# A change to a kernel

A Trainium2 kernel in raw Bass. Each change is traced through the code before it is run; then its result is given, and at the end why.

## The inputs

From the reference program:

~~~python
D_MODEL = 1024
BATCH = 1
SEQ = 4096
DEPTH = 1
HEAD_DIM = 64
SB_WIDTH = D_MODEL // 2
SB_HEADS = SB_WIDTH // HEAD_DIM
LRU_WIDTH = D_MODEL // 4
LRU_BLOCKS = LRU_WIDTH // HEAD_DIM
XA_WIDTH = D_MODEL // 4
XA_HEADS = XA_WIDTH // HEAD_DIM
D_MIX = SB_WIDTH + LRU_WIDTH + XA_WIDTH
N_MEM = 256
CONV_WIDTH = 4
LRU_C = 8.0
Q_BLOCK = 128
EPS = 1e-6
IN_SPLITS = (SB_WIDTH, SB_WIDTH, SB_WIDTH, SB_WIDTH, LRU_WIDTH, LRU_WIDTH, XA_WIDTH, XA_WIDTH)
D_IN = 4 * SB_WIDTH + 2 * LRU_WIDTH + 2 * XA_WIDTH
kernel_name = 'hymba_style_stickbreak_rglru_memxattn'
_drawn_inputs = setup_inputs
def setup_inputs(seed: int = 0) -> dict:
    key = jax.random.key(seed)
    ks = jax.random.split(key, 20)
    f32 = jnp.float32
    def gain(k, shape):
        return 1.0 + 0.02 * jax.random.normal(k, shape, f32)
    u = jax.random.uniform(ks[12], (DEPTH, LRU_WIDTH), f32, minval=0.9, maxval=0.999)
    a0 = u ** (1.0 / LRU_C)
    return {
        'x': jax.random.normal(ks[0], (BATCH, SEQ, D_MODEL), f32),
        'mem': jax.random.normal(ks[1], (BATCH, N_MEM, D_MODEL), f32),
        'norm_g': gain(ks[2], (DEPTH, D_MODEL)),
        'w_in': jax.random.normal(ks[3], (DEPTH, D_MODEL, D_IN), f32) * D_MODEL ** -0.5,
        'sb_q_g': gain(ks[4], (DEPTH, HEAD_DIM)),
        'sb_k_g': gain(ks[5], (DEPTH, HEAD_DIM)),
        'conv_w': jax.random.normal(ks[6], (DEPTH, CONV_WIDTH, LRU_WIDTH), f32) * CONV_WIDTH ** -0.5,
        'conv_b': 0.01 * jax.random.normal(ks[7], (DEPTH, LRU_WIDTH), f32),
        'w_rg': jax.random.normal(ks[8], (DEPTH, LRU_BLOCKS, HEAD_DIM, HEAD_DIM), f32) * HEAD_DIM ** -0.5,
        'b_rg': 0.01 * jax.random.normal(ks[9], (DEPTH, LRU_WIDTH), f32),
        'w_ig': jax.random.normal(ks[10], (DEPTH, LRU_BLOCKS, HEAD_DIM, HEAD_DIM), f32) * HEAD_DIM ** -0.5,
        'b_ig': 0.01 * jax.random.normal(ks[11], (DEPTH, LRU_WIDTH), f32),
        'lru_lambda': jnp.log(a0) - jnp.log1p(-a0),
        'xa_q_g': gain(ks[13], (DEPTH, HEAD_DIM)),
        'xa_k_g': gain(ks[14], (DEPTH, HEAD_DIM)),
        'mem_g': gain(ks[15], (DEPTH, D_MODEL)),
        'w_mem_kv': jax.random.normal(ks[16], (DEPTH, D_MODEL, 2 * XA_WIDTH), f32) * D_MODEL ** -0.5,
        'w_out': jax.random.normal(ks[17], (DEPTH, D_MIX, D_MODEL), f32) * D_MIX ** -0.5,
    }
def setup_inputs(seed=0):
    import zlib
    import numpy as np
    out = dict(_drawn_inputs(seed))
    spreads = {}
    factors = {'norm_g': 5.681,
     'sb_q_g': 8.0,
     'sb_k_g': 8.0,
     'conv_b': 12.635,
     'b_rg': 64.0,
     'b_ig': 64.0,
     'xa_q_g': 8.0,
     'xa_k_g': 8.0,
     'mem_g': 8.0}
    for name, (base, spread) in spreads.items():
        noise = np.random.default_rng([zlib.crc32(name.encode()), seed]).standard_normal(out[name].shape)
        drawn = base * np.exp(spread * noise) if base else spread * noise
        out[name] = __import__('jax').numpy.asarray(drawn.astype(out[name].dtype))
    for name, factor in factors.items():
        out[name] = (out[name] * factor).astype(out[name].dtype)
    return out
~~~

## The kernel

This version passes the check below. Parts that the changes do not touch are left out, as marked.

~~~python
from contextlib import ExitStack
import numpy as np
import concourse.bass as bass
from concourse import mybir
F32 = mybir.dt.float32
F16 = mybir.dt.float16
BF16 = mybir.dt.bfloat16
I32 = mybir.dt.int32
U32 = mybir.dt.uint32
ALU = mybir.AluOpType
ACT = mybir.ActivationFunctionType
AX = mybir.AxisListType
RMAX = bass.bass_isa.ReduceOp.max
P = 128
EPS = 1e-6
TOP = 2.0 ** 14
XTOP = 2.0 ** 10
WTOP = 2.0 ** 14
VDOWN = 2.0 ** -20
# ... lines 20 to 22 left out
def hybrid_layer(nc, x, x_turned, mem, w_in_g, w_out_g, w_kv_v, per_partition, gain_rows, gate_blocks, out):
    S, D = x.shape[1], x.shape[2]
    NT = S // P
    KD = D // P
    GC = 512
    HD = 64
    HS = D // 2 // HD
    HX = D // 4 // HD
    NM = mem.shape[1]
    MT = NM // P
    LW = D // 4
    LH = LW // P
    TAPS = 4
    KT = 2
# ... lines 37 to 40 left out
    HB = HS // 2
    G_Q, G_K, G_V, G_SG, G_LRU, G_XA = range(6)
    ORDER = [G_Q, G_K, G_XA, G_LRU, G_SG, G_V]
    OC = D // GC
# ... lines 45 to 54 left out
    with ctx:
# ... lines 56 to 70 left out
        probs = fail_g[:, at:at + HX * NM].rearrange("p (h m) -> p h m", m=NM)
        at += HX * NM
        v_back = fail_g[:, at:at + 2 * GC].bitcast(F16).rearrange("p (b a n) -> p b a n", b=2, a=2)
        xy = sb("xy", [P, D])
        x_t32 = sb("x_t32", [P, KD, P])
        ones = sb("ones", [P, P])
        x_hi = sb("x_hi", [P, KD, P], F16)
        x_lo = sb("x_lo", [P, KD, P], F16)
# ... lines 79 to 86 left out
        v_sb = sb("v_sb", [P, 2, 2, GC], F16)
# ... lines 88 to 91 left out
        turned = sb("turned", [P, 2, 2 * HB, P], F16)
        squares = turned[:, 0, :, :].rearrange("p c t -> p (c t)").bitcast(F32)
# ... lines 94 to 104 left out
        halves = spare[:, 0:D].bitcast(F16).rearrange("p (a c) -> p a c", a=2)
# ... lines 106 to 109 left out
        ident = sb("ident", [P, P])
# ... lines 111 to 123 left out
        gain_exp = few(2)
# ... lines 125 to 129 left out
        mhalf_c = few(1)
# ... lines 131 to 145 left out
        unscale = sb("unscale", [P, 8])
# ... lines 147 to 150 left out
        ss_x = few(1)
        rs_x = few(1)
# ... lines 153 to 165 left out
        y_exp = few(1)
        y_inv = few(1)
        y_top = few(1)
        y_un = sb("y_un", [P, 2, OC])
# ... lines 170 to 175 left out
        wo_stage = wo_slots.bitcast(F32).rearrange("p (s n) -> p s n", n=GC)
# ... lines 177 to 184 left out
        take_waste = take[:, :, :].rearrange("p h s -> p (h s)").bitcast(BF16)[:, 0:D]
        gains = gate[:, 0, 0:4 * HD].rearrange("p (g d) -> p g d", d=HD)
        first_halves = gate[:, 1, :].bitcast(F16).rearrange("p (a c) -> p a c", a=2)
        first_xq_halves = xc[:, :, :].rearrange("p h t -> p (h t)").bitcast(F16).rearrange("p (a c) -> p a c", a=2)
        sum_waste = k_t[:, :, :, :, :].rearrange("p b a c t -> p (b a c t)").bitcast(BF16)
        mk_raw = y_hi[:, :, :].rearrange("p k t -> p (k t)").bitcast(F32)
        mk_squares = y_lo[:, :, :].rearrange("p k t -> p (k t)").bitcast(F32)
        out_diag = mk_squares[:, 0:2 * P].rearrange("p (c t) -> p c t", t=P)
        bank = [ctx.enter_context(nc.psum_tensor(f"bank{i}", [P, GC], F32)) for i in range(8)]
        PROJ = bank[0:2]
        SCORE = bank[2:4]
        TURN = bank[4:6]
        SMALL = bank[6]
# ... lines 198 to 206 left out
        proj_done = [sem(f"proj_done{c}") for c in range(6)]
        out_done = [sem(f"out_done{c}") for c in range(OC)]
        qk_turned = sem("qk_turned")
        w_turned = sem("w_turned")
        p_turned = sem("p_turned")
        y_turned = sem("y_turned")
        x_loaded = sem("x_loaded")
# ... lines 214 to 224 left out
        ident_moved = sem("ident_moved")
# ... lines 226 to 240 left out
        fail_ones = sem("fail_ones")
# ... lines 242 to 247 left out
        m_kv_sq = sem("m_kv_sq")
# ... lines 249 to 255 left out
        def have(eng, signal, tile, each=1, short=0, ahead_of_loop=False):
            if not isinstance(tile, int) or tile >= 0:
                eng.wait_ge(signal, each * (tile + 1) - short)
                if ahead_of_loop or (not isinstance(tile, int) and eng.engine.name in alone):
                    eng.sem_inc(passed, 1)
        def have_dma(eng, signal, tile):
            have(eng, signal, tile, 16)
# ... lines 263 to 268 left out
        def diagonal_of(tile):
            return tanh_l[:, 0, :] if isinstance(tile, int) and tile < 2 else rs_diag
        def have_turned(eng, signal, tile):
            have(eng, signal, tile, 32)
# ... lines 273 to 326 left out
        def _(sp):
# ... lines 328 to 355 left out
            def turn(dst, src, signal):
                sp.dma_start(dst, src, transpose=True).then_inc(signal, 16)
# ... lines 358 to 361 left out
            def body(n, p):
                X, A, B, C = stages(n)
# ... lines 364 to 392 left out
                if X and not (isinstance(n, int) and n < 0):
# ... lines 394 to 397 left out
                    sp.dma_start(x_t32[:, :, :], x_turned[n + 1]).then_inc(xt_loaded, 16)
                if isinstance(n, int) and n == 0:
# ... lines 400 to 404 left out
# ... lines 405 to 410 stand in the diff
                    have_dma(sp, kept["q"], n - 1)
                    have(sp, s["xa_scores"], n - 1)
                    for part, signal in ((0, s["qk_high"]), (1, s["qk_low"])):
# ... lines 414 to 417 left out
                        turn(xq_t[:, part], xq_half, qk_turned)
# ... lines 419 to 430 stand in the diff
                    if isinstance(n, int) and n == 0:
                        sp.wait_ge(fail_ones, 1)
# ... lines 433 to 435 left out
                    sp.dma_start(v_back[HALF:P, p, :, :], v_sb[0:HALF, p, :, :]).then_inc(v_back_old, 16)
                    sp.dma_start(v_back[0:HALF, q, :, :], v_sb[HALF:P, p, :, :]).then_inc(v_back_new, 16)
# ... lines 438 to 459 left out
        def _(pool):
# ... lines 461 to 487 left out
            def lru_rate():
# ... lines 489 to 507 left out
                pool.tensor_tensor(rate[:, :], tiny[:, 4, :], tiny[:, 5, :], ALU.add).then_inc(lam_made, 1)
            def body(n, p):
                X, A, B, C = stages(n)
                first = isinstance(n, int) and n == 0
                last, after, end = near_end(n)
                def mask(d):
                    have(pool, s["sig"], n - d)
# ... lines 515 to 522 stand in the diff
                    if isinstance(n, int) and n == 1:
                        pool.wait_ge(masks_copied, 32)
                    mask(1)
                if A:
# ... lines 527 to 533 left out
                    pool.tensor_scalar(rs[:, :], ss[:, :], 1.0 / HD, EPS, ALU.mult, ALU.add).then_inc(s["rs_mid"], 1)
# ... lines 535 to 539 left out
                if B:
# ... lines 541 to 558 stand in the diff
                    pool.memset(k_t[:, 0, :, :, 0:HALF], 0.0).then_inc(zeroed, 1)
                    pool.wait_ge(m_kv, MT)
# ... lines 561 to 563 left out
                    pool.memset(fail[:, :, HW:SEG], 1.0).then_inc(fail_ones, 1)
# ... lines 565 to 568 left out
        def _(act):
# ... lines 570 to 578 left out
            def memory_values(m):
                at = slice(m * HX * HD, (m + 1) * HX * HD)
                act.wait_ge(m_kv, m + 1)
                act.wait_ge(m_rs, 1)
                row = rs_m[:, m:m + 1]
                act.activation(mv_raw[m], SCORE[m][:, HX * HD:2 * HX * HD], ACT.Copy, scale=row)
                act.activation(mk_raw[:, at], SCORE[m][:, 0:HX * HD], ACT.Copy, scale=row)
                act.activation(mk_squares[:, at], SCORE[m][:, 0:HX * HD], ACT.Square, scale=row).then_inc(m_kv_sq, 1)
# ... lines 587 to 596 left out
            def out_sum(c):
                loaded = 16 * STAGE[:c].count(STAGE[c])
                act.wait_ge(stage_loaded[STAGE[c]], loaded + (16 if c == 6 else 32))
                if c == 6:
                    act.wait_ge(w_lo, highs(4))
                for i, ks in enumerate((slice(0, 4), slice(4, 6), slice(6, KD))):
                    act.wait_ge(w_sum, 6 + OUT_SUMS * (c - 6) + i)
                    n_sum = (ks.stop - ks.start) * GC
                    act.activation(wo_waste[:, 0:n_sum], staged_out(c, ks).rearrange("p k n -> p (k n)"), ACT.Abs,
                                   accum_out=out_rows[:, c - 6, i:i + 1]).then_inc(w_sum, 1)
# ... lines 607 to 626 left out
            def body(n, p):
                X, A, B, C = stages(n)
# ... lines 629 to 631 left out
                def sigmoids(d):
                    have(act, s["scores"], n - d)
                    for odd in range(2):
                        z = SCORE[odd][:, :].rearrange("p (h s) -> p h s", s=HW)
                        act.activation(fail[:, odd::2, 0:HW], z, ACT.Sigmoid, scale=past_scale[:, 0:1])
                        last = act.activation(take[:, odd::2, :], z, ACT.Sigmoid, scale=near_scale[:, 0:1])
                    last.then_inc(s["sig"], 1)
                def weights_high(d):
                    have(act, s["w"], n - d)
# ... lines 641 to 660 stand in the diff
                    have(act, s["qk_low"], n - 1)
                    act.activation(q_raw[:, :, :], PROJ[0][:, :].rearrange("p (h d) -> p h d", d=HD), ACT.Copy,
                                   scale=unscale[:, G_Q:G_Q + 1])
                    act.activation(squares, PROJ[0][:, :], ACT.Square, scale=unscale[:, G_Q:G_Q + 1]
                                   ).then_inc(s["q_read"], 1)
                if first:
                    chunk_sum(3)
                    chunk_high(2)
# ... lines 669 to 676 stand in the diff
                    have(act, proj_done[1], n)
# ... lines 678 to 682 left out
                if first:
# ... lines 684 to 692 stand in the diff
# ... lines 693 to 699 left out
                if first:
# ... lines 701 to 711 stand in the diff
                    if isinstance(n, int) and n == 1:
# ... lines 713 to 717 left out
                    last.then_inc(s["gates_read"], 1)
# ... lines 719 to 728 left out
                    for h in range(HX):
# ... lines 730 to 742 stand in the diff
                    have(act, proj_done[3], n)
                    u = unscale[:, G_LRU:G_LRU + 1]
# ... lines 745 to 750 stand in the diff
                    for raw, half in zip((q_raw, k_raw, xq_raw), halves_of_heads(n, 0)):
# ... lines 752 to 762 stand in the diff
                    act.activation(beta[:, :, :], beta[:, :, :], ACT.Sqrt).then_inc(s["beta_done"], 1)
                if A:
                    have(act, proj_done[4], n)
                    have_dma(act, kept["gate"], n - 1)
                    act.activation(gate[:, p, 0:GC], PROJ[0][:, :], ACT.Sigmoid, scale=unscale[:, G_SG:G_SG + 1]
# ... lines 768 to 778 stand in the diff
                    have(act, s["w_low"], n - 1)
                    sigmoids(0)
                if A:
# ... lines 782 to 786 left out
                    have_dma(act, kept["v"], n - 1)
# ... lines 788 to 798 stand in the diff
                    if A:
# ... lines 800 to 806 stand in the diff
            act.dma_start(ident_flat, ident_rows).then_inc(ident_moved, 16)
            act.wait_ge(ident_moved, 16)
            flat = ident_flat.rearrange("r c -> (r c)")[0:P * P].rearrange("(p j) -> p j", j=P)
            act.dma_start(ident[:, :], flat).then_inc(ident_moved, 16)
# ... lines 811 to 828 left out
        def _(dve):
# ... lines 830 to 833 left out
            def w_next(ins):
                w_count[0] += 1
                ins.then_inc(w_step, 1)
                dve.wait_ge(w_step, w_count[0])
# ... lines 838 to 884 left out
            def chunk_low(c, part=None):
                dve.wait_ge(w_factor, min(c, 6) + 1)
                for i, ks in enumerate(pieces(c)):
                    if part not in (None, i):
                        continue
                    dve.wait_ge(w_hi, highs(c) - len(pieces(c)) + i + 1)
                    factor = g_scaled[:, c % 2, i:i + 1] if c < 6 else out_factor[:, c - 6:c - 5]
                    dve.scalar_tensor_tensor(pair_of(c, 1, ks), staged(c, ks), factor, pair_of(c, 0, ks),
                                             ALU.mult, ALU.subtract).then_inc(w_lo, 1)
            def out_rows_top():
                dve.wait_ge(w_sum, 6 + OC * OUT_SUMS)
                w_next(dve.tensor_reduce(gain_top[:, :], out_rows[:, :, :], AX.X, ALU.max))
                for c in range(OC):
                    last = dve.tensor_scalar(out_diag[:, c, :], ident[:, :], gain_top[:, c:c + 1], None, ALU.mult)
                last.then_inc(w_top, 1)
            def out_chunk_factors():
                dve.wait_ge(w_wide, 7)
                w_next(dve.tensor_reduce(gain_top[:, :], TURN[1][:, 0:OC * P].rearrange("p (c t) -> p c t", t=P),
                                         AX.X, ALU.max))
                w_next(dve.tensor_scalar(gain_exp[:, :], gain_top[:, :], 1e-30, None, ALU.max))
                w_next(dve.tensor_scalar(gain_exp[:, :].bitcast(U32), gain_exp[:, :].bitcast(U32), EXPONENT, None,
                                         ALU.bitwise_and))
                dve.tensor_scalar(unscale[:, 6:6 + OC], gain_exp[:, :], 1.0 / TOP, None, ALU.mult)
                w_next(dve.reciprocal(gain_top[:, :], gain_exp[:, :]))
                dve.tensor_scalar(out_factor[:, :], gain_top[:, :], TOP, None, ALU.mult).then_inc(w_factor, 1)
            def memory_turned(m):
# ... lines 911 to 916 left out
            def memory_keys():
                for m in range(MT):
                    dve.wait_ge(m_kv_sq, m + 1)
                    at = slice(m * HX * HD, (m + 1) * HX * HD)
                    dve.tensor_reduce(ss_m[:, m * HX:(m + 1) * HX], mk_squares[:, at].rearrange("p (h d) -> p h d", d=HD),
                                      AX.X, ALU.add).then_inc(m_kv_sum, 1)
            def memory_values_top():
                for m in range(MT):
                    last = dve.tensor_reduce(mv_rows[:, m:m + 1], mv_raw[m], AX.X, ALU.max, apply_absolute_value=True)
                last.then_inc(mv_step, 1)
                dve.wait_ge(mv_step, 1)
                w_next(dve.tensor_reduce(mv_max[:, :], mv_rows[:, :], AX.X, ALU.max))
                dve.tensor_scalar(mv_diag, ident[:, :], mv_max[:, :], None, ALU.mult).then_inc(mv_made, 1)
# ... lines 930 to 951 left out
            def memory_keys_norm():
                dve.wait_ge(m_rs, 2)
                heads = mk_raw.rearrange("p (h d) -> p h d", d=HD)
                dve.tensor_tensor(heads, heads, rs_m[:, :].unsqueeze(2).to_broadcast([P, MT * HX, HD]), ALU.mult
                                  ).then_inc(m_kv_norm, 1)
# ... lines 957 to 971 left out
            def body(n, p):
                X, A, B, C = stages(n)
# ... lines 974 to 977 left out
                def next_chunk(c):
                    chunk_top(c + 1)
# ... lines 980 to 990 stand in the diff
# ... lines 991 to 994 left out
                def convolution(d):
# ... lines 996 to 1003 left out
                    for j in range(TAPS):
                        if j:
                            have(dve, s["conv"], n - d, TAPS, TAPS - j)
                        for h in range(LH):
# ... lines 1008 to 1010 left out
                            else:
# ... lines 1012 to 1021 stand in the diff
                                      squares[:, 0:heads * HD].rearrange("p (h d) -> p h d", d=HD), AX.X, ALU.add
# ... lines 1023 to 1047 left out
                def second_half(tile, parity):
                    have(dve, out_done[1], tile)
                    dve.scalar_tensor_tensor(x_res[:, GC:D], PROJ[1][:, :], y_un[:, parity, 1:2], x_res[:, GC:D],
                                             ALU.mult, ALU.add).then_inc(s["out_ready"], 1)
                def mix_low(d):
                    have(dve, s["y_high"], n - d)
# ... lines 1054 to 1065 stand in the diff
                    dve.tensor_tensor(x_t32[:, :, :], x_t32[:, :, :],
                                      SMALL[:, 0:P].unsqueeze(1).to_broadcast([P, KD, P]), ALU.mult
                                      ).then_inc(s["x_scaled"], 1)
                def silu(signal, done, src, cols, group):
                    have(dve, signal, n)
                    dve.scalar_tensor_tensor(gate[:, p, cols], src, unscale[:, group:group + 1], gate[:, p, cols],
                                             ALU.mult, ALU.mult).then_inc(done, 1)
                if A:
                    head_sums(s["q_read"], s["q_sum"], 0, HS)
# ... lines 1075 to 1104 stand in the diff
                        last = dve.tensor_reduce(mx[:, odd::2], SCORE[odd][:, :].rearrange("p (h s) -> p h s", s=NM),
# ... lines 1106 to 1112 left out
                if A:
                    have(dve, s["rs_done"], n)
                    have(dve, s["k_gained"], n)
                    for raw, at, heads in ((q_raw, 0, HS), (k_raw, HS, HS), (xq_raw, 2 * HS, HX)):
                        last = dve.tensor_tensor(raw[:, :, :], raw[:, :, :],
# ... lines 1118 to 1124 stand in the diff
                    have(dve, s["beta_steps"], n - 1, 3, 2)
                    dve.reciprocal(beta[:, :, :], beta[:, :, :]).then_inc(s["beta_steps"], 1)
                    have(dve, s["beta_steps"], n - 1, 3, 1)
# ... lines 1128 to 1137 stand in the diff
                        last = dve.scalar_tensor_tensor(low, raw[:, :, :].rearrange("p h d -> p (h d)"), scale, high,
# ... lines 1139 to 1154 stand in the diff
                    have(dve, s["u_done"], n - 1)
                    for h in range(LH):
# ... lines 1157 to 1163 stand in the diff
                    dve.reciprocal(rden[:, :], den[:, :]).then_inc(s["rden_done"], 1)
                    have(dve, s["rden_done"], n - 1)
# ... lines 1166 to 1195 stand in the diff
                if C:
                    have(dve, out_done[0], n - 2)
                    have_dma(dve, res_loaded, n - 2)
                    dve.scalar_tensor_tensor(x_res[:, 0:GC], PROJ[0][:, :], y_un[:, p, 0:1], x_res[:, 0:GC],
                                             ALU.mult, ALU.add).then_inc(s["out0_read"], 1)
# ... lines 1201 to 1214 left out
                if B:
# ... lines 1216 to 1220 left out
                    have(dve, s["y_steps"], n - 1, 4, 2)
                    dve.tensor_scalar(y_exp[:, :].bitcast(U32), y_max[:, :].bitcast(U32), EXPONENT, None, ALU.bitwise_and
                                      ).then_inc(s["y_steps"], 1)
                    have(dve, s["y_steps"], n - 1, 4, 1)
                    dve.tensor_scalar(y_un[:, q, :], unscale[:, 6:6 + OC], y_exp[:, :], 1.0 / TOP, ALU.mult, ALU.mult)
                    dve.reciprocal(y_inv[:, :], y_exp[:, :]).then_inc(s["y_steps"], 1)
                    have(dve, s["y_steps"], n - 1, 4)
                    have(dve, s["y_high"], n - 2)
                    dve.tensor_scalar(y_top[:, :], y_inv[:, :], TOP, None, ALU.mult).then_inc(s["y_factor"], 1)
# ... lines 1230 to 1236 stand in the diff
# ... lines 1237 to 1306 left out
        def _(pe):
# ... lines 1308 to 1317 left out
            def out_wide():
                pe.wait_ge(w_top, 7)
                for c in range(OC):
                    last = pe.matmul(TURN[1][:, c * P:(c + 1) * P], ones[:, :], out_diag[:, c, :], start=True, stop=True)
                last.then_inc(w_wide, 1)
# ... lines 1323 to 1337 left out
            def memory_keys_turn():
                pe.wait_ge(m_kv_norm, 1)
                for c in range(MT * HX // 2):
                    last = pe.transpose(TURN[0][:, c * P:(c + 1) * P], mk_raw[:, c * P:(c + 1) * P], ident[:, :])
                last.then_inc(m_turned, 1)
# ... lines 1343 to 1349 left out
            def body(n, p):
                X, A, B, C = stages(n)
# ... lines 1352 to 1363 left out
                def near_scores(d):
# ... lines 1365 to 1377 left out
                    for c in range(HS // 2):
                        for a, b in ((0, 0), (0, 1), (1, 0)):
                            for top in (0, HALF):
                                for odd in range(2):
                                    r = slice(odd * HD, (odd + 1) * HD)
                                    last = pe.matmul(SCORE[odd][top:top + HALF, c * HW:(c + 1) * HW],
# ... lines 1384 to 1389 stand in the diff
# ... lines 1390 to 1403 left out
                def values_product():
# ... lines 1405 to 1420 left out
                    for h in range(LH):
                        last = pe.transpose(SMALL[:, (2 + h) * P:(3 + h) * P], h_sb[:, h, :], ident[:, :])
# ... lines 1423 to 1432 stand in the diff
                project(0, [(s["gate_sb"], n - 1), (s["out0_read"], n - 3)])
# ... lines 1434 to 1447 stand in the diff
                if static and n == 0:
# ... lines 1449 to 1472 left out
                if static and n == 0:
# ... lines 1474 to 1489 stand in the diff
# ... lines 1490 to 1501 left out
# ... lines 1502 to 1509 stand in the diff
# ... lines 1510 to 1596 left out
~~~

## The check

Each version is built for the chip and then run in the instruction-level simulator with its race detector on. The run must end, and the outputs must be finite and agree with the reference within bounds. A version can fail by a data race, a semaphore race, a deadlock, NaN or inf, wrong values, a read of memory that it has not written, or a refusal by the build. The simulator fills memory that was never written with NaN and refuses most reads of bytes that still belong to an earlier tile.

## Change 1, to the kernel above

~~~diff
--- before.py
+++ after.py
@@ -405,6 +405,15 @@
                     sp.dma_start(restart[HALF:P, :], restart[0:HALF, :]).then_inc(masks_copied, 16)
                 if B and not after:
                     weights_turned(1)
+                early = isinstance(n, int) and n == 1
+                def probs_turned():
+                    have(sp, s["heads"], n - 1)
+                    have(sp, s["p_high"], n - 1)
+                    turn(turned[:, 0], halves[:, 0, :], p_turned)
+                    have(sp, s["p_low"], n - 1)
+                    turn(turned[:, 1], halves[:, 1, :], p_turned)
+                if early:
+                    probs_turned()
                 if A:
                     if isinstance(n, int) and n == 0:
                         sp.wait_ge(w_sum, 6)
@@ -419,12 +428,8 @@
                 if A:
                     have_dma(sp, kept["gate"], n - 1)
                     keep("gate", gate_kept, gate[:, p, 0:GC], n, [s["gate_sb"]])
-                if B:
-                    have(sp, s["heads"], n - 1)
-                    have(sp, s["p_high"], n - 1)
-                    turn(turned[:, 0], halves[:, 0, :], p_turned)
-                    have(sp, s["p_low"], n - 1)
-                    turn(turned[:, 1], halves[:, 1, :], p_turned)
+                if B and not early:
+                    probs_turned()
                 if A:
                     have_dma(sp, kept["v"], n - 1)
                     keep("v", v_kept, v_sb[:, p, :, :], n, [s["v_read"]])
@@ -515,8 +520,16 @@
                     pool.tensor_tensor(take[:, :, HALF:], take[:, :, HALF:],
                                        seen[:, :].unsqueeze(1).to_broadcast([P, HS, HALF]), ALU.mult
                                        ).then_inc(s["masked"], 1)
+                def row_factor():
+                    have(pool, s["x_sq"], n + 1)
+                    have(pool, s["x_diag"], n)
+                    pool.tensor_scalar(rs_x[:, :], ss_x[:, :], 1.0 / D / XTOP ** 2, EPS / XTOP ** 2, ALU.mult, ALU.add
+                                       ).then_inc(s["x_rs_mid"], 1)
+                    have(pool, s["x_rs_mid"], n + 1)
+                    pool.tensor_tensor(rs_x[:, :], rs_x[:, :], mhalf_c[:, :], ALU.pow).then_inc(s["x_rs"], 1)
                 if first:
                     lru_rate()
+                    row_factor()
                     memory_rows()
                     band_masks()
                 if B and not after:
@@ -541,18 +554,15 @@
                     have(pool, s["gates_read"], n - 1)
                     have(pool, s["conv"], n - 1, TAPS)
                     pool.tensor_tensor(in_g[:, :, :], in_g[:, :, :], xc[:, :, :], ALU.mult).then_inc(s["ui_done"], 1)
+                    if isinstance(n, int) and n == 1:
+                        row_factor()
                     have(pool, s["beta_done"], n - 1)
                     have(pool, s["ui_done"], n - 1)
                     pool.tensor_tensor(in_g[:, :, :], in_g[:, :, :], beta[:, :, :], ALU.mult).then_inc(s["u_done"], 1)
                 if last:
                     mask(0)
-                if X:
-                    have(pool, s["x_sq"], n + 1)
-                    have(pool, s["x_diag"], n)
-                    pool.tensor_scalar(rs_x[:, :], ss_x[:, :], 1.0 / D / XTOP ** 2, EPS / XTOP ** 2, ALU.mult, ALU.add
-                                       ).then_inc(s["x_rs_mid"], 1)
-                    have(pool, s["x_rs_mid"], n + 1)
-                    pool.tensor_tensor(rs_x[:, :], rs_x[:, :], mhalf_c[:, :], ALU.pow).then_inc(s["x_rs"], 1)
+                if X and not (isinstance(n, int) and n in (0, 1)):
+                    row_factor()
                 if first:
                     memory_heads()
                     pool.wait_ge(w_sum, 6)
@@ -641,20 +651,38 @@
                     have_turned(act, p_turned, n - d - 1)
                     act.activation(halves[:, 0, :], take[:, :, :].rearrange("p h s -> p (h s)"), ACT.Copy, scale=WTOP
                                    ).then_inc(s["w_high"], 1)
+                def row_squares():
+                    have_dma(act, x_loaded, n + 1)
+                    if not first:
+                        have(act, s["xq_sum"], n)
+                    if B:
+                        have(act, s["w_low"], n - 1)
+                    act.activation(take_waste if B else squares.bitcast(BF16), xy[:, :], ACT.Square, accum_out=ss_x[:, :]
+                                   ).then_inc(s["x_sq"], 1)
+                def rows_high():
+                    have(act, s["x_scaled"], n + 1)
+                    if A:
+                        have(act, proj_done[5], n)
+                    act.activation(x_hi[:, :, :], x_t32[:, :, :], ACT.Copy).then_inc(s["x_hi_done"], 1)
                 if first:
+                    row_squares()
                     chunk_high(0)
                     chunk_sum(1)
                     chunk_high(1)
                     chunk_sum(2)
-                if B and not after:
+                early = isinstance(n, int) and n == 1
+                def key_halo():
                     have(act, qk_turned, n - 1, 96)
                     for part in range(2):
                         last = act.activation(k_t[:, p, part, :, 0:HALF], k_t[:, q, part, :, P:], ACT.Copy)
                     last.then_inc(s["k_halo"], 1)
-                early = isinstance(n, int) and n == 1
-                if early:
-                    act.wait_ge(fail_ones, 1)
-                    sigmoids(1)
+                def probs_high():
+                    have(act, s["p_done"], n - 1)
+                    have_turned(act, w_turned, n - 1)
+                    act.activation(halves[:, 0, :], probs[:, :, :].rearrange("p h m -> p (h m)"), ACT.Copy, scale=WTOP
+                                   ).then_inc(s["p_high"], 1)
+                if B and not (after or early):
+                    key_halo()
                 if A:
                     have(act, proj_done[0], n)
                     have(act, s["x_sq"], n)
@@ -669,8 +697,9 @@
                     memory_rows()
                 if early:
                     out_sum(6)
+                    key_halo()
                 if isinstance(n, int) and n == 2:
-                    chunk_high(6, 1)
+                    chunk_high(6, 0)
                 if B and not (after or early):
                     sigmoids(1)
                 if A:
@@ -684,9 +713,10 @@
                     chunk_sum(4)
                     chunk_high(3)
                 if early:
-                    out_sum(7)
+                    act.wait_ge(fail_ones, 1)
+                    sigmoids(1)
                 if isinstance(n, int) and n == 2:
-                    chunk_high(6, 2)
+                    chunk_high(6, 1)
                 if A:
                     have(act, proj_done[2], n)
                     have(act, s["k_sum"], n)
@@ -701,11 +731,11 @@
                     chunk_sum(5)
                     chunk_high(4)
                 if isinstance(n, int) and n == 2:
-                    chunk_high(6, 3)
+                    chunk_high(6, 2)
                 if B and not after:
                     weights_high(1)
                 if isinstance(n, int) and n == 2:
-                    chunk_high(7, 0)
+                    chunk_high(6, 3)
                 if B:
                     have(act, s["gates_done"], n - 1)
                     have(act, s["h_done"], n - 2)
@@ -730,13 +760,10 @@
                         last = act.activation(probs[:, h, :], SCORE[h % 2][:, (h // 2) * NM:(h // 2 + 1) * NM], ACT.Exp,
                                               bias=neg_mx[:, h:h + 1], scale=near_scale[:, 1:2], accum_out=den[:, h:h + 1])
                     last.then_inc(s["p_done"], 1)
-                if X:
-                    have_dma(act, x_loaded, n + 1)
-                    have(act, s["xq_sum"], n)
-                    if B:
-                        have(act, s["w_low"], n - 1)
-                    act.activation(take_waste if B else squares.bitcast(BF16), xy[:, :], ACT.Square, accum_out=ss_x[:, :]
-                                   ).then_inc(s["x_sq"], 1)
+                if early:
+                    probs_high()
+                if X and not first:
+                    row_squares()
                 if isinstance(n, int) and n < 0:
                     lru_exp()
                 if A:
@@ -745,6 +772,7 @@
                     act.activation(lx_raw[:, :], PROJ[1][:, 0:LW], ACT.Copy, scale=u)
                     act.activation(gate[:, p, D // 2:D // 2 + LW], PROJ[1][:, LW:GC], ACT.Sigmoid, scale=u
                                    ).then_inc(s["lru_read"], 1)
+                def heads_high():
                     have(act, s["normed"], n)
                     have_turned(act, y_turned, n - 2)
                     have(act, qk_turned, n - 1, 96)
@@ -752,11 +780,12 @@
                         scale = QTOP if raw is not k_raw else gain_inv[:, 0:1]
                         last = act.activation(half, raw[:, :, :].rearrange("p h d -> p (h d)"), ACT.Copy, scale=scale)
                     last.then_inc(s["qk_high"], 1)
+                if A and not first:
+                    heads_high()
                 if first:
-                    for m in range(MT):
-                        memory_values(m)
                     chunk_high(5)
                 if isinstance(n, int) and n == 2:
+                    chunk_high(7, 0)
                     chunk_high(7, 1)
                 if B:
                     have(act, s["beta_steps"], n - 1, 3)
@@ -768,11 +797,11 @@
                                    ).then_inc(s["sg_read"], 1)
                 if isinstance(n, int) and n == 2:
                     chunk_high(7, 2)
-                if B:
-                    have(act, s["p_done"], n - 1)
-                    have_turned(act, w_turned, n - 1)
-                    act.activation(halves[:, 0, :], probs[:, :, :].rearrange("p h m -> p (h m)"), ACT.Copy, scale=WTOP
-                                   ).then_inc(s["p_high"], 1)
+                if first:
+                    memory_values(0)
+                    rows_high()
+                if B and not early:
+                    probs_high()
                 if isinstance(n, int) and n == 2:
                     chunk_high(7, 3)
                 if last_one:
@@ -788,11 +817,11 @@
                     act.activation(v_sb[:, p, 0, :], PROJ[1][:, :], ACT.Copy, scale=VDOWN).then_inc(s["v_hi"], 1)
                 if last_one:
                     weights_high(0)
-                if X:
-                    have(act, s["x_scaled"], n + 1)
-                    if A:
-                        have(act, proj_done[5], n)
-                    act.activation(x_hi[:, :, :], x_t32[:, :, :], ACT.Copy).then_inc(s["x_hi_done"], 1)
+                if first:
+                    heads_high()
+                    memory_values(1)
+                if X and not first:
+                    rows_high()
                 if B:
                     have(act, s["y_factor"], n - 1)
                     have_turned(act, y_turned, n - 2)
@@ -800,7 +829,7 @@
                         have(act, qk_turned, n, 96)
                     act.activation(y_halves[:, 0, :], xy[:, :], ACT.Copy, scale=y_top[:, :]).then_inc(s["y_high"], 1)
                 if early:
-                    chunk_high(6, 0)
+                    out_sum(7)
                 if isinstance(n, int) and n < 0:
                     chunk_sum(0)
             act.wait_ge(ident_rows_made, 2)
@@ -980,11 +1009,18 @@
                     chunk_factor(c)
                     chunk_rows(c + 1)
                     chunk_low(c)
+                def row_diagonal():
+                    have(dve, s["x_rs"], n + 1)
+                    have(dve, s["x_wide"], n)
+                    if isinstance(n, int) and n < 0:
+                        dve.wait_ge(ident_moved, 32)
+                    dve.tensor_scalar(diagonal_of(n + 1), ident[:, :], rs_x[:, :], None, ALU.mult).then_inc(s["x_diag"], 1)
                 if first:
                     chunk_factor(0)
                     chunk_low(0)
                     chunk_top(1)
                     chunk_rows(1)
+                    row_diagonal()
                     chunk_factor(1)
                     chunk_low(1)
                     for m in range(MT):
@@ -1012,10 +1048,10 @@
                                 last = dve.scalar_tensor_tensor(xc[:, h, :], tap, cw[:, h, j:j + 1], xc[:, h, :],
                                                                 ALU.mult, ALU.add)
                         last.then_inc(s["conv"], 1)
-                if B and not after:
-                    convolution(1)
                 if early:
                     memory_values_bound()
+                elif B and not after:
+                    convolution(1)
                 def head_sums(signal, done, at, heads):
                     have(dve, signal, n)
                     dve.tensor_reduce(ss[:, at:at + heads],
@@ -1054,12 +1090,6 @@
                     have(dve, s["y_factor"], n - d)
                     dve.scalar_tensor_tensor(y_halves[:, 1, :], xy[:, :], y_top[:, :], y_halves[:, 0, :],
                                              ALU.mult, ALU.subtract).then_inc(s["y_low"], 1)
-                def row_diagonal():
-                    have(dve, s["x_rs"], n + 1)
-                    have(dve, s["x_wide"], n)
-                    if isinstance(n, int) and n < 0:
-                        dve.wait_ge(ident_moved, 32)
-                    dve.tensor_scalar(diagonal_of(n + 1), ident[:, :], rs_x[:, :], None, ALU.mult).then_inc(s["x_diag"], 1)
                 def scale_rows():
                     have(dve, s["x_wide"], n + 1)
                     have_dma(dve, xt_loaded, n + 1)
@@ -1075,30 +1105,53 @@
                 if first:
                     next_chunk(2)
                 if early:
+                    memory_values_split()
                     memory_keys_turned()
+                    convolution(1)
                 if third:
-                    chunk_low(6, 1)
+                    out_chunk_factors()
+                    chunk_low(6, 0)
+                if first:
+                    scale_rows()
                 if A:
                     head_sums(s["k_read"], s["k_sum"], HS, HS)
                 if first:
                     next_chunk(3)
                 if third:
-                    chunk_low(6, 2)
+                    chunk_low(6, 1)
                 if B and not after:
                     stick(1)
                 if A:
                     head_sums(s["xa_read"], s["xq_sum"], 2 * HS, HX)
                     silu(s["xa_read"], s["gate_x"], PROJ[0][:, HX * HD:GC], slice(D - HX * HD, D), G_XA)
                 if third:
-                    chunk_low(6, 3)
+                    chunk_low(6, 2)
                 if B and not after:
                     weights_low(1)
+                if third:
+                    chunk_low(6, 3)
+                def silu_lru():
+                    silu(s["lru_read"], s["gate_l"], PROJ[1][:, LW:GC], slice(D // 2, D // 2 + LW), G_LRU)
+                def silu_stick():
+                    silu(s["sg_read"], s["gate_sb"], PROJ[0][:, :], slice(0, GC), G_SG)
+                def rows_low():
+                    have(dve, s["x_hi_done"], n + 1)
+                    dve.tensor_tensor(x_lo[:, :, :], x_t32[:, :, :], x_hi[:, :, :], ALU.subtract
+                                      ).then_inc(s["x_lo_done"], 1)
+                def values_low():
+                    have(dve, s["v_hi"], n)
+                    dve.scalar_tensor_tensor(v_sb[:, p, 1, :], PROJ[1][:, :], VDOWN, v_sb[:, p, 0, :],
+                                             ALU.mult, ALU.subtract).then_inc(s["v_read"], 1)
+                def probs_low():
+                    have(dve, s["p_high"], n - 1)
+                    dve.scalar_tensor_tensor(halves[:, 1, :], probs[:, :, :].rearrange("p h m -> p (h m)"), WTOP,
+                                             halves[:, 0, :], ALU.mult, ALU.subtract).then_inc(s["p_low"], 1)
                 if first:
                     next_chunk(4)
-                if early:
-                    memory_values_split()
-                if third:
-                    chunk_low(7, 0)
+                    chunk_factor(5)
+                    silu_lru()
+                    chunk_low(5)
+                    silu_stick()
                 if B:
                     have(dve, s["xa_scores"], n - 1)
                     for odd in range(2):
@@ -1118,7 +1171,10 @@
                                                  rs[:, at:at + heads].unsqueeze(2).to_broadcast([P, heads, HD]), ALU.mult)
                     last.then_inc(s["normed"], 1)
                 if first:
-                    row_diagonal()
+                    rows_low()
+                    values_low()
+                if early:
+                    probs_low()
                 if B:
                     have(dve, s["tanh_done"], n - 1)
                     dve.tensor_scalar(beta[:, :, :], tanh_l[:, :, :], -1.0, 1.0, ALU.mult, ALU.add).then_inc(s["beta_steps"], 1)
@@ -1128,10 +1184,11 @@
                     flat = "p h t -> p (h t)"
                     dve.scalar_tensor_tensor(beta[:, :, :].rearrange(flat), tanh_l[:, :, :].rearrange(flat), -2.0,
                                              beta[:, :, :].rearrange(flat), ALU.mult, ALU.mult).then_inc(s["beta_steps"], 1)
+                if A and not first:
+                    silu_lru()
                 if early:
-                    out_rows_top()
+                    row_diagonal()
                 if A:
-                    silu(s["lru_read"], s["gate_l"], PROJ[1][:, LW:GC], slice(D // 2, D // 2 + LW), G_LRU)
                     have(dve, s["qk_high"], n)
                     for raw, high, low in zip((q_raw, k_raw, xq_raw), halves_of_heads(n, 0), halves_of_heads(n, 1)):
                         scale = QTOP if raw is not k_raw else gain_inv[:, 0:1]
@@ -1139,16 +1196,16 @@
                                                         ALU.mult, ALU.subtract)
                     last.then_inc(s["qk_low"], 1)
                 if first:
-                    chunk_factor(5)
-                    chunk_low(5)
+                    memory_keys()
+                    memory_values_top()
+                    memory_keys_norm()
+                if third:
+                    chunk_low(7, 0)
+                    chunk_low(7, 1)
+                if early:
                     scale_rows()
-                    memory_keys()
-                if third:
-                    chunk_low(7, 1)
-                if A:
-                    silu(s["sg_read"], s["gate_sb"], PROJ[0][:, :], slice(0, GC), G_SG)
-                if early:
-                    out_chunk_factors()
+                if A and not first:
+                    silu_stick()
                 if third:
                     chunk_low(7, 2)
                 if B:
@@ -1157,7 +1214,7 @@
                         last = dve.tensor_tensor_scan(h_sb[:, h, :], decay[:, h, :], in_g[:, h, :],
                                                       h_sb[:, h, P - 1:P], ALU.mult, ALU.add)
                     last.then_inc(s["h_done"], 1)
-                if X and not first:
+                if X and not (first or early):
                     row_diagonal()
                 if B:
                     have(dve, s["p_done"], n - 1)
@@ -1166,30 +1223,20 @@
                     gx = gate[:, q, D - HX * HD:D].rearrange("p (h d) -> p h d", d=HD)
                     dve.scalar_tensor_tensor(gx, gx, mv_un[:, :], rden[:, :].unsqueeze(2).to_broadcast([P, HX, HD]),
                                              ALU.mult, ALU.mult).then_inc(s["gx_done"], 1)
-                    have(dve, s["p_high"], n - 1)
-                    dve.scalar_tensor_tensor(halves[:, 1, :], probs[:, :, :].rearrange("p h m -> p (h m)"), WTOP,
-                                             halves[:, 0, :], ALU.mult, ALU.subtract).then_inc(s["p_low"], 1)
+                    if not early:
+                        probs_low()
                 if third:
                     chunk_low(7, 3)
                 if last_one:
                     convolution(0)
                     stick(0)
-                def values_low():
-                    have(dve, s["v_hi"], n)
-                    dve.scalar_tensor_tensor(v_sb[:, p, 1, :], PROJ[1][:, :], VDOWN, v_sb[:, p, 0, :],
-                                             ALU.mult, ALU.subtract).then_inc(s["v_read"], 1)
+                if early:
+                    rows_low()
                 if A and not first:
                     values_low()
-                if X:
-                    if not first:
-                        scale_rows()
-                    have(dve, s["x_hi_done"], n + 1)
-                    dve.tensor_tensor(x_lo[:, :, :], x_t32[:, :, :], x_hi[:, :, :], ALU.subtract
-                                      ).then_inc(s["x_lo_done"], 1)
-                if first:
-                    values_low()
-                    memory_values_top()
-                    memory_keys_norm()
+                if X and not (first or early):
+                    scale_rows()
+                    rows_low()
                 if isinstance(n, int) and n < 0:
                     chunk_top(0)
                     chunk_rows(0)
@@ -1230,7 +1277,7 @@
                 if B and not last_one:
                     mix_low(1)
                 if early:
-                    chunk_low(6, 0)
+                    out_rows_top()
                 if after:
                     second_half(n - 2, p)
             dve.memset(ident_rows, 0.0).then_inc(ident_rows_made, 1)
@@ -1384,6 +1431,11 @@
                                                      q_t[r, a, c, top:top + HALF], keys[r, b, c, top:top + HW],
                                                      start=a + b == 0, stop=a == 1)
                     last.then_inc(s["scores"], 1)
+                def spread_rows():
+                    have(pe, s["x_diag"], n + 1)
+                    if B:
+                        have(pe, s["gates_read"], n - 1)
+                    pe.matmul(SMALL[:, 0:P], ones[:, :], diagonal_of(n + 1), start=True, stop=True).then_inc(s["x_wide"], 1)
                 def out_first():
                     have_turned(pe, y_turned, n - 2)
                     if static and n == 2:
@@ -1423,10 +1475,6 @@
                     last.then_inc(s["mixed"], 1)
                 if static and n == 0:
                     chunk_wide(0)
-                if static and n == 1:
-                    pe.wait_ge(m_kv_sq, MT)
-                    have(pe, s["x_scaled"], n)
-                    near_scores(1)
                 if A:
                     have(pe, s["x_hi_done"], n)
                     have(pe, s["x_lo_done"], n)
@@ -1434,14 +1482,20 @@
                 if static and n == 0:
                     chunk_wide(1)
                     memory_turn()
-                if static and n == 1:
+                early = static and n == 1
+                if early:
                     values_wide()
-                    memory_keys_turn()
-                if B and not (after or static and n == 1):
+                if static and n == 2:
+                    out_wide()
+                if B and not (after or early):
                     near_scores(1)
                 project(1, [(s["v_read"], n - 1), (s["out_ready"], n - 3)])
+                if early:
+                    memory_keys_turn()
+                    near_scores(1)
                 if static and n == 0:
                     chunk_wide(2)
+                    spread_rows()
                     memory_product(0, 0)
                     chunk_wide(3)
                 project(2, [(s["q_read"], n)])
@@ -1474,16 +1528,7 @@
                     memory_product(1, 0)
                     chunk_wide(5)
                     memory_product(1, 1)
-                def spread_rows():
-                    have(pe, s["x_diag"], n + 1)
-                    if B:
-                        have(pe, s["gates_read"], n - 1)
-                    pe.matmul(SMALL[:, 0:P], ones[:, :], diagonal_of(n + 1), start=True, stop=True).then_inc(s["x_wide"], 1)
                 project(4, [(s["gate_x"], n)])
-                if static and n == 0:
-                    spread_rows()
-                if static and n == 1:
-                    out_wide()
                 if after:
                     out_second(range(KD // 2, KD))
                 if B:
@@ -1502,8 +1547,10 @@
                     last.then_inc(s["heads"], 1)
                 if last_one:
                     near_scores(0)
+                if early:
+                    spread_rows()
                 project(5, [(s["gate_l"], n)])
-                if X and not (static and n == 0):
+                if X and not (static and n in (0, 1)):
                     spread_rows()
                 if C:
                     out_first()
~~~

### Trace

1. The diff, in order.
- SP: `probs_turned` (`halves` to `turned`, `p_turned`) goes ahead of the q/k turns at n=1.
- Pool: `row_factor` (`ss_x`, `rs_x`, `x_rs`) goes to the front at n=0, and between `ui_done` and `u_done` at n=1.
- ACT: `row_squares` is first at n=0 and drops its `xq_sum` wait there. `key_halo` and `sigmoids(1)` go later at n=1, and `probs_high` earlier. `heads_high`, `memory_values` and `rows_high` are reordered at n=0. `chunk_high(6, ..)` goes to n=2, and `out_sum(7)` to the end of n=1.
- DVE: `row_diagonal`, `scale_rows`, `rows_low`, `values_low`, `silu_*`, `probs_low` and `convolution(1)` are reordered. `out_rows_top` (`out_rows`, `out_diag`, `w_top`) goes to the end of n=1, and `out_chunk_factors` to n=2.
- PE: the explicit waits `m_kv_sq` and `x_scaled` before `near_scores(1)` go. `spread_rows` is earlier. `out_wide` goes to n=2 after `project(0)`.

2. Does early `row_squares` at n=0 overwrite `ss_x` before Pool has read row 0? ACT at n=-1 ran `rows_high`, which waits on `x_scaled`(0). Behind that stand `x_wide`, `x_diag` and `x_rs` of tile 0, and Pool's `row_factor` read `ss_x` before `x_rs`. The order holds.

3. Its waste output is `squares`, since B is false. ACT writes `squares` again for `q_read` at n=0 and its `x_sq` wait asks only for 1 or more, while this write brings it to 2. DVE waits on `x_rs`(1) in `row_diagonal`, which follows Pool's wait for `x_sq` = 2, and then runs `chunk_factor(1)`. `chunk_low(1)` uses `w_factor` at 2. `chunk_high(1)` presumably takes the same factor before the q read; its wait is left out. On that reading a chain closes the overlap.

4. Is there a cycle at n=0? The ACT order is `lru_read`, `chunk_high(5)`, `sg_read`, `memory_values(0)`, `rows_high`, `v_hi`, `heads_high`, `memory_values(1)`. The DVE order is `chunk_factor(5)`, `silu_lru`, `chunk_low(5)`, `silu_stick`, `normed`, `rows_low`, `values_low`, the qk low parts, then `memory_keys`. `rows_high` needs `proj_done[5]`, which needs `gate_l`(0) and chunk 5, both produced by DVE before `normed`. `heads_high` needs `normed`, which DVE issues before it waits on `x_hi_done`(1). Both orders run through.

5. Does `near_scores(1)` at n=1 overwrite SCORE while ACT still reads the memory product there? `memory_keys_turn` now precedes it and waits on `m_kv_norm`. DVE raises that after `memory_keys` waited on `m_kv_sq` = 1 and then 2, and those increments follow ACT's last reads of SCORE[0] and SCORE[1]. The removed `x_scaled` wait is carried by PE's wait on `x_hi_done`(1), since `rows_high` waits on `x_scaled`(1).

6. Is there a cycle at n=1 and n=2 over the output weights? At n=2 the ACT's `chunk_high(6, 0)` needs `w_factor` 7. DVE gives it in `out_chunk_factors` after `w_wide` 7, and PE gives that in `out_wide` after `project(0)`. That needs `w_top` 7 from the end of n=1, and `out_rows_top` needs `w_sum` = 6 + 2·3 = 12, from `out_sum(7)` at the end of ACT's n=1. Nothing loops back.

7. What memory does the delayed `out_rows_top` write? The lines are `mk_squares = y_lo[...]...bitcast(F32)` and `out_diag = mk_squares[:, 0:2 * P]`. `y_lo` is the F16 low half of the turned y, 8·128·2 = 2048 bytes a partition, and `out_diag` is its first 1024 bytes. Before the change `out_rows_top` ran at n=1 ahead of the y work of tile 0, and `out_wide` read `out_diag` after `project(4)`, before the PE transposes ending in `last.then_inc(s["mixed"], 1)`. The y values of tile 0 come from that product, so `y_high`(0), `y_low`(0) and the turn all came after the last read of `out_diag`.

8. After the change DVE at n=1 runs `if B and not last_one: mix_low(1)`, which raises `y_low`(0), and then `if early: out_rows_top()`. `y_low`(0) is what releases the DMA transpose of `y_halves[:, 1, :]`, whose natural destination is `y_lo`. Its SP lines are left out, but PE's `out_first` at n=2 waits on `y_turned` of n-2 = 0. Does anything hold DVE's write of `out_diag` behind that turn's end, or the turn behind PE's read? `out_rows_top` waits only on `w_sum` 12. ACT's `out_sum(7)` raises it and waits on the staging loads, `w_sum` and, for c=6 only, `w_lo`; it has no `y_turned`(0). ACT's last `have_turned(act, y_turned, n - 2)` at n=1 names tile -1 and does nothing. The SP hunks add no wait on `w_wide`.

9. Could the turn fall wholly after `out_wide`? It would have to wait for PE's n=2 work past `project(0)`. ACT's `heads_high` at n=2 waits on `y_turned`(0), and no printed SP line ties that turn to `w_wide` or `proj_done[0]`(2). If instead the turn ends first, `out_diag` overwrites 4 of the 8 column blocks of `y_lo` before `out_first` reads them. The Trainium skill's DMA page puts the ordering in the completion semaphore alone, so the DMA write and the DVE write are unordered.

10. Other early moves: `row_diagonal` at n=1 writes `rs_diag`, whose aliases are left out. `probs_turned` before the q/k turns at n=1 waits on `heads`(0), which PE raises before its `spread_rows` and `project(5)`; `qk_turned`(1) is needed only by later work, and `probs_high` and `probs_low` were moved ahead of the qk parts to match. No cycle shows.

11. Weighing. The reorderings at n=0 and the dropped PE waits are covered by chains. The alias of `out_diag` on `y_lo` lost the order that `out_wide` before `mixed` had given it. DVE's write at the end of n=1 and PE's read at n=2 now overlap the low y turn of tile 0. The race detector should report this before any wrong value is compared. The left-out SP wait is the one remaining doubt. The forecast is a data race on `y_lo`.

Verdict before the run: it fails with a data race (chance of passing: 17 in 100).

### Result

The version read memory that it had not written, or went out of bounds.

~~~text
RuntimeError: Attempt to read data for sbuf tensor unscale (id: 45) accessed memory that's uninitialized
~~~

## Trying a fix

The message names `unscale`, read before it was written. Columns 6 and 7 come only from `out_chunk_factors`, which the change moved from n=1 to n=2. At n=1 the DVE still runs `y_un[:, q, :]` from `unscale[:, 6:6 + OC]` for tile 0, so that read is first. Its result is first needed by C at n=2. A repair must form this `y_un` after the factors; `y_exp` still holds tile 0's value then, so the late schedule can stay. Steps 7 to 9 found a second fault: `out_diag` lies in `y_lo`, unordered with tile 0's low turn. The first 1024 bytes of `take` are free from `w_low`(0) and n=1's `row_squares` until the sigmoids of tile 1. Those wait on `scores`(1), which PE issues after `out_wide`.

~~~diff
--- before.py
+++ after.py
@@ -190,5 +190,5 @@
         mk_raw = y_hi[:, :, :].rearrange("p k t -> p (k t)").bitcast(F32)
         mk_squares = y_lo[:, :, :].rearrange("p k t -> p (k t)").bitcast(F32)
-        out_diag = mk_squares[:, 0:2 * P].rearrange("p (c t) -> p c t", t=P)
+        out_diag = take_waste.bitcast(F32)[:, 0:2 * P].rearrange("p (c t) -> p c t", t=P)
         bank = [ctx.enter_context(nc.psum_tensor(f"bank{i}", [P, GC], F32)) for i in range(8)]
         PROJ = bank[0:2]
@@ -1111,4 +1111,5 @@
                 if third:
                     out_chunk_factors()
+                    w_next(dve.tensor_scalar(y_un[:, p, :], unscale[:, 6:6 + OC], y_exp[:, :], 1.0 / TOP, ALU.mult, ALU.mult))
                     chunk_low(6, 0)
                 if first:
@@ -1270,5 +1271,6 @@
                                       ).then_inc(s["y_steps"], 1)
                     have(dve, s["y_steps"], n - 1, 4, 1)
-                    dve.tensor_scalar(y_un[:, q, :], unscale[:, 6:6 + OC], y_exp[:, :], 1.0 / TOP, ALU.mult, ALU.mult)
+                    if not early:
+                        dve.tensor_scalar(y_un[:, q, :], unscale[:, 6:6 + OC], y_exp[:, :], 1.0 / TOP, ALU.mult, ALU.mult)
                     dve.reciprocal(y_inv[:, :], y_exp[:, :]).then_inc(s["y_steps"], 1)
                     have(dve, s["y_steps"], n - 1, 4)
~~~

Tile 0's `y_un` now follows the write of `unscale` columns 6 and 7, and precedes both the new `y_exp` and C's read at n=2. `w_next` counts its own step, so no total breaks. `out_diag` leaves `y_lo`, and PE's order before `scores`(1) guards its new place without extra space. The risks are left-out aliases of `take` and `rs_diag`, and a reordered read elsewhere that the early stop hid; passing is still somewhat likelier than not. Chance of passing: 66 in 100.

The patched version passed the check.

The run confirms that `unscale` is written before each read and that both moves together pass; the patched version was not run on a chip. It cures the fault and keeps the change's schedule. The `out_diag` hunk was not tested alone. "free from `w_low`(0)" rests on a guess that no left-out alias uses those bytes of `take`.

## Why change 1 failed

The rule that decides the case is the checker's: VectorE may not read unwritten SBUF memory. In the kernel before the change, DVE's program order put the write first and the helper's `w_next` wait behind it covered it: `out_chunk_factors()` stood under `if early:`, ahead of the `if B:` block that forms `y_un` for tile 0. No wait at that reader names the factors, so nothing held it back once the writer left n=1. A chip would be harmed: `y_un` would take whatever SBUF held, and `scalar_tensor_tensor` multiplies tile 0's output by it.

The trace in hindsight. Step 6 followed the moved `out_chunk_factors()` only through `w_factor`, `w_wide`, `w_top` and `w_sum` and closed with "Nothing loops back". It never listed the helper's other output, `unscale[:, 6:6 + OC]`, nor its readers. The hunks, the printed `out_chunk_factors` and the printed `y_un` line alone gave the failure.

Steps 7 to 9 found another weakness, the alias of `out_diag` on `y_lo`. The patched version moves `out_diag` into `take`, so its pass neither proves nor refutes that race, and the failing run stopped on `unscale` and named no race; the printed order makes the suspicion likely right. Step 11 ranked it first although the read of `unscale` is certain in DVE's program order at n=1. Its forecast of a data race, and its sentence that the race detector should report one before any wrong value is compared, did not come true. Step 9's "4 of the 8 column blocks" is right: 1024 of 2048 bytes.

To carry over. When a helper moves to a later iteration, list every buffer it writes, not only its semaphores, and find each reader that still runs in the iterations between the old place and the new one.
